# A change to a kernel

A Trainium2 kernel in raw Bass. Each change is traced through the code before it is run; then its result is given, and at the end why.

## The inputs

From the reference program:

~~~python
D_MODEL = 1024
BATCH = 1
SEQ = 512
DEPTH = 2
D_CONV = D_MODEL
CONV_WIDTH = 3
RET_HEADS = 4
RET_QK_DIM = 128
RET_V_DIM = 256
RET_QK = RET_HEADS * RET_QK_DIM
RET_V = RET_HEADS * RET_V_DIM
CHUNK = 128
ROPE_BASE = 10000.0
D_FF = 4 * D_MODEL
EPS = 1e-6
MAX_START = 1024
IN_SIZES = (D_CONV, D_CONV, D_CONV, RET_QK, RET_QK, RET_V, RET_V, D_MODEL, D_MODEL)
D_IN = 3 * D_CONV + 2 * RET_QK + 2 * RET_V + 2 * D_MODEL
DEPTH_2 = 1
MEM_LEN = 256
NSA_HEADS = 8
NSA_KV_HEADS = 2
NSA_HEAD_DIM = 64
NSA_REP = NSA_HEADS // NSA_KV_HEADS
CMP_BLOCK = 32
CMP_STRIDE = 16
SEL_BLOCK = 64
N_SELECT = 16
WINDOW = 512
Q_BLOCK = 128
NSA_WIDTH = NSA_HEADS * NSA_HEAD_DIM
KV_WIDTH = NSA_KV_HEADS * NSA_HEAD_DIM
GMLP_WIDTH = 256
GMLP_GROUPS = 4
GMLP_CHUNK = 128
CONV_WIDTH_2 = 256
CONV_TAPS = 31
MIX_WIDTH = NSA_WIDTH + GMLP_WIDTH + CONV_WIDTH_2
IN_WIDTH = sum(IN_SPLITS)
XATTN_HEADS = 4
XATTN_HEAD_DIM = D_MODEL // XATTN_HEADS
D_FF_2 = 2816
FFN_CONV_TAPS = 3
NEG_INF = -1e30
def setup_inputs(seed=0):
    out = dict(first_inputs(seed))
    for name, value in second_inputs(seed + 1).items():
        if name != "x":
            out[name + "_2"] = value
    return out
def setup_inputs(seed=0):
    import zlib
    import numpy as np
    out = dict(_drawn_inputs(seed))
    spreads = {}
    factors = {'ret_norm': 6.43,
     'mix_norm_g_2': 3.499,
     'gmlp_ln_g_2': 8.0,
     'gmlp_ln_b_2': 8.0,
     'gmlp_bs_2': 8.0,
     'conv_dw_b_2': 3.565,
     'conv_ln_g_2': 6.051,
     'conv_ln_b_2': 7.83,
     'mix_out_g_2': 3.609,
     'xattn_norm_g_2': 8.0,
     'mem_norm_g_2': 8.0,
     'ffn_norm_g_2': 4.938,
     'ffn_dw_b_2': 4.994,
     'final_norm_g_2': 2.913}
    for name, (base, spread) in spreads.items():
        noise = np.random.default_rng([zlib.crc32(name.encode()), seed]).standard_normal(out[name].shape)
        drawn = base * np.exp(spread * noise) if base else spread * noise
        out[name] = __import__('jax').numpy.asarray(drawn.astype(out[name].dtype))
    for name, factor in factors.items():
        out[name] = (out[name] * factor).astype(out[name].dtype)
    return out
~~~

## The kernel

This version passes the check below. Parts that the changes do not touch are left out, as marked.

~~~python
from contextlib import ExitStack
import numpy as np
import concourse.bass as bass
from concourse import mybir
F32 = mybir.dt.float32
F32R = mybir.dt.float32r
I32 = mybir.dt.int32
ALU = mybir.AluOpType
ACT = mybir.ActivationFunctionType
AX = mybir.AxisListType.X
P = 128
T = 512
D = 1024
KB = D // P
NC = T // P
LAYERS = 2
HEADS = 4
DV = 256
# ... lines 19 to 28 left out
UNITS = 152
LAYER_SPLITS = 72
# ... lines 31 to 37 left out
MEM = 256
# ... lines 39 to 75 left out
S_AT = [(0, 0), (1, 0), (2, 0), (1, S_COLS[1])]
P_AT = [sum(S_COLS[:j]) for j in range(NC)]
def layer_stack_kernel(nc, d, out):
    ctx = ExitStack()
    with ctx:
        def sb(name, shape, dt=F32):
            return ctx.enter_context(nc.sbuf_tensor(name, shape, dt))
        def sem(name):
            return ctx.enter_context(nc.semaphore(name))
        x = sb("x", [P, KB * T])
        raw = [sb(f"raw{i}", [P, KB, P]) for i in range(2)]
        wh = [sb(f"wh{i}", [P, KB, P], F32R) for i in range(4)]
        wl = [sb(f"wl{i}", [P, KB, P], F32R) for i in range(4)]
        with nc.sbuf_tensor("a_f32", [P, 2 * KB * T], F32) as a_f32:
            af = a_f32
        ah, al = sb("ah", [P, KB * T], F32R), sb("al", [P, KB * T], F32R)
# ... lines 92 to 97 left out
        d1, d2 = sb("d1", [P, KB * T]), sb("d2", [P, KB * T])
# ... lines 99 to 115 left out
        mv = sb("mv", [P, NC, 2])
# ... lines 117 to 122 left out
        mean_d = sb("mean_d", [P, P])
# ... lines 124 to 129 left out
        def columns(t, at, n):
            return t[:, at:at + n].rearrange("p (l k) -> p l k", k=KB)
# ... lines 132 to 139 left out
        acc, sq, rstd2 = d2[:, 0:T], d2[:, T:2 * T], d2[:, 2 * T:3 * T]
        cos_r, sin_r = d2[:, 3 * T:4 * T], d2[:, 4 * T:5 * T]
        p_dec = [d1[:, 1280 * i:1280 * (i + 1)] for i in range(2)]
        o_at = [(t[:, at:at + T], t[:, at + T:at + 2 * T]) for t, at in ((d2, 4 * T), (d2, 6 * T), (d1, 2560), (d1, 0))]
        o_sum = d1[:, 2560 + 2 * T:2560 + 3 * T]
# ... lines 145 to 152 left out
        cmp_w1 = [d1[:, i * 2048:(i + 1) * 2048].rearrange("p (n j) -> p n j", j=HD) for i in range(2)]
# ... lines 154 to 164 left out
        part_r = [d1[:, i * T:(i + 1) * T] for i in range(3)]
        part_acc = [d1[:, (3 + i) * T:(4 + i) * T] for i in range(3)]
        part_sq = [d1[:, 6 * T:7 * T], d1[:, 7 * T:8 * T], cf[:, 14 * T:15 * T], cf[:, 15 * T:16 * T]]
        part_x = [tmp2[:], tmp[0][:]]
        mem_vt = cf[:, 10 * T:14 * T]
        xq_t = [d1[:, f * T:(f + 1) * T] for f in range(KB)]
        x_p = bf[:, 0:2 * T].rearrange("p (c m) -> p c m", c=NC)
        x_pt = d2[:, 2 * T:4 * T].rearrange("p (m q) -> p m q", m=2)
        unit_ps = [ctx.enter_context(nc.psum_tensor(f"unit_ps{i}", [P, T], F32)) for i in range(2)]
        aux = ctx.enter_context(nc.psum_tensor("aux", [P, 4, T], F32))
        o_banks = ctx.enter_context(nc.psum_tensor("o_banks", [P, 2, T], F32))
        o_ps = [o_banks[:, i] for i in range(2)]
        stat_ps = aux[:, 3]
        v_ps = [[o_ps[0], o_ps[1], unit_ps[0][:], unit_ps[1][:]], [aux[:, c] for c in range(NC)]]
        ang = d2[:, 3 * T:4 * T]
        def two_k(t):
            return t[:].rearrange("p a b -> p (a b)").rearrange("p (k f) -> p k f", k=2)
        raw_in = [sem(f"raw_in{i}") for i in range(2)]
        w_hi, w_lo, mm, evac = sem("w_hi"), sem("w_lo"), sem("mm"), sem("evac")
        x_in = [sem(f"x_in{i}") for i in range(4)]
        vec_in, const_in, pos_in = sem("vec_in"), sem("const_in"), sem("pos_in")
        ones_set = sem("ones_set")
        in_src, in_hi, in_lo = sem("in_src"), sem("in_hi"), sem("in_lo")
# ... lines 188 to 194 stand in the diff
        o_sq_sum = sem("o_sq_sum")
        o_sq, var_done, o_std, y_done = sem("o_sq"), sem("var_done"), sem("o_std"), sem("y_done")
        vec2_in, c2_in, mem_in = sem("vec2_in"), sem("c2_in"), sem("mem_in")
        win_done, att_v, z_act, gate_tok = sem("win_done"), sem("att_v"), sem("z_act"), sem("gate_tok")
        z_tr, cmp_mm, cmp_gelu, cmp_out = sem("z_tr"), sem("cmp_mm"), sem("cmp_gelu"), sem("cmp_out")
        gm_tr, gm_var, gm_std, gm_ready, ws_ready, mix_mm, mixed = (sem("gm_tr"), sem("gm_var"), sem("gm_std"), sem("gm_ready"),
                                                             sem("ws_ready"), sem("mix_mm"), sem("mixed"))
        mem_sq, mem_rms, mem_scaled, mem_tr, mem_hi, mem_lo = (sem("mem_sq"), sem("mem_rms"), sem("mem_scaled"), sem("mem_tr"),
                                                               sem("mem_hi"), sem("mem_lo"))
        s_att, s_cmp, shift_att, shift_cmp = sem("s_att"), sem("s_cmp"), sem("shift_att"), sem("shift_cmp")
        exp_att, exp_cmp, p_ready, pc_ready = sem("exp_att"), sem("exp_cmp"), sem("p_ready"), sem("pc_ready")
        t_att, pt_ready, o_att, o_taken = sem("t_att"), sem("pt_ready"), sem("o_att"), sem("o_taken")
        cv_sum, cv_mean, cv_cen, cv_sq, cv_sqs, cv_var, cv_std, cv_n, cv_y = (sem(n) for n in (
            "cv_sum", "cv_mean", "cv_cen", "cv_sq", "cv_sqs", "cv_var", "cv_std", "cv_n", "cv_y"))
        part_src, part_sqd, part_sum, part_ms, part_std = (sem(n) for n in ("part_src", "part_sqd", "part_sum", "part_ms", "part_std"))
        src2 = sem("src2")
        mv_tr, mv_ready, gm_ms_out = sem("mv_tr"), sem("mv_ready"), sem("gm_ms_out")
        xs_mm, xs_shift, x_exp, xp_ready, xt_mm, xt_copy, xo_mm = (sem(n) for n in (
            "xs_mm", "xs_shift", "x_exp", "xp_ready", "xt_mm", "xt_copy", "xo_mm"))
        ffn_src, ffn_tap, ffn_pre, ffn_silu = sem("ffn_src"), sem("ffn_tap"), sem("ffn_pre"), sem("ffn_silu")
        gained, rstd_half, fin_x = sem("gained"), sem("rstd_half"), [sem(f"fin_x{i}") for i in range(2)]
        out_st = sem("out_st")
        dve_begun, pe_begun = sem("dve_begun"), sem("pe_begun")
        block = ctx.enter_context(nc.Block())
        def blk(t, f):
            return t[:, bass.ds(f * T, T)]
# ... lines 221 to 225 left out
        def _(sp):
            w_in = d["w_in"].rearrange("l (k p) f -> p (l k) f", p=P)
            w_sq = {n: d[n].rearrange("l (k p) f -> p (l k) f", p=P) for n in ("w_conv_out", "w_ret_out", "w_o", "w_up", "w_down")}
            x_src = d["x"].rearrange("(k p) t -> p k t", p=P)
            x_dst = x[:].rearrange("p (k t) -> p k t", k=KB)
            def load_x(i):
                sp.dma_start(x_dst[:, 2 * i:2 * i + 2], x_src[:, 2 * i:2 * i + 2]).then_inc(x_in[i], 16)
            for l in range(LAYERS):
                for f in range(KB):
                    if l or f > 1:
                        sp.wait_ge(w_lo, l * UNITS + VV + f + 1)
# ... lines 237 to 243 stand in the diff
                        u = l * UNITS + first + f
                        sp.wait_ge(w_lo, u + 1)
                        sp.dma_start(raw[j % 2][:], src[:, bass.ds(k0, KB), bass.ds(f * P + col, P)]).then_inc(raw_in[j % 2], 16)
                    units(sp, n, body)
                k_l = l * KB
                for first, col, n in ((QK, W_IN_COL[QK], 8), (CC, W_IN_COL[CC], 16), (CB, W_IN_COL[CB], 8), (G, W_IN_COL[G], 16)):
                    load(first, w_in, k_l, col, n)
                load(CONV, w_sq["w_conv_out"], k_l, 0)
# ... lines 252 to 260 left out
            sp.wait_ge(in_lo, LAYERS * LAYER_SPLITS)
# ... lines 262 to 270 left out
            for i, name in enumerate(("gmlp_ln_g", "gmlp_ln_b")):
# ... lines 272 to 275 left out
            def load2(u, src, col, n_col=P, k0=0, n_k=KB):
                sp.wait_ge(w_lo, u + 1)
                sp.dma_start(raw[u % 2][:, 0:n_k, 0:n_col], src[:, k0:k0 + n_k, col:col + n_col]).then_inc(raw_in[u % 2], 16)
            def load_units(u0, n, src, col, step=P):
                with sp.Fori(0, n // 4) as i:
                    for j in range(4):
                        u = u0 + j
                        sp.wait_ge(w_lo, i * 4 + (u + 1))
                        sp.dma_start(raw[u % 2][:], src[:, :, bass.ds(i * (4 * step) + (col + j * step), P)]).then_inc(raw_in[u % 2], 16)
            v2 = {n: d[n].rearrange("(k p) f -> p k f", p=P) for n in ("w_in_2", "w_out_2", "wq_2", "wk_2", "wv_2", "wo_2", "up_2", "down_2")}
            for f, col in enumerate(Z_COLS):
                load2(U2 + f, v2["w_in_2"], col)
# ... lines 288 to 293 left out
            def load_pairs(u0, b0, n):
                with sp.Fori(0, n // 2) as i:
                    for j in range(4):
                        u = u0 + j
                        sp.wait_ge(w_lo, i * 4 + (u + 1))
                        sp.dma_start(raw[u % 2][:], v2["up_2"][:, :, bass.ds(i * (2 * P) + ((j % 2) * F2 + (b0 + j // 2) * P), P)]).then_inc(raw_in[u % 2], 16)
            def load_down(u0, b0, n):
                with sp.Fori(0, 2) as i:
                    for j in range(4):
                        u = u0 + j
# ... lines 304 to 312 left out
        def _(pool):
            pool.memset(eps[:, 0:1], EPS)
            pool.memset(eps[:, 1:2], EPS * EPS)
            pool.memset(mean_d[:], 1.0 / D)
            pool.memset(mean_n[:], 1.0 / (NSA_HEADS * HD))
            pool.memset(mean_v[:], 1.0 / DV).then_inc(ones_set, 1)
            pool.sem_inc(w_lo, 2)
            def body(u, j):
                pool.wait_ge(w_hi, u + 1)
                pool.tensor_tensor(wl[j][:], raw[j % 2][:], wh[j][:].bitcast(F32), ALU.subtract).then_inc(w_lo, 1)
            units(pool, U_END // 4 * 4, body)
            for u in range(U_END // 4 * 4, U_END):
                body(u, u % 4)
            pool.wait_ge(gained, KB)
            pool.wait_ge(rstd_half, 1)
            for k in range(KB):
                early = x[:, k * T:k * T + T // 2]
                pool.tensor_tensor(early, early, rstd[:, 0:T // 2], ALU.mult).then_inc(fin_x[0], 1)
        @block.scalar
# ... lines 332 to 341 stand in the diff
            def split_norm(src, g, k):
                act.activation(blk(ah if g[0] == "a" else bh, k), src, ACT.Copy, scale=g[1]).then_inc(in_hi, 1)
                act.activation(sq, src, ACT.Square).then_inc(sq_done, 1)
            def first_split(k):
                act.wait_ge(x_in[k // 2], 16)
                act.activation(blk(ah, k), blk(x, k), ACT.Copy, scale=gains[:, 0, k:k + 1]).then_inc(in_hi, 1)
            def first_square(k):
                act.activation(blk(d1, k), blk(x, k), ACT.Square).then_inc(sq_done, 1)
            act.wait_ge(vec_in, 16)
# ... lines 351 to 369 left out
            act.wait_ge(ones_set, 1)
            def sqrt_ms(n, dst=rstd[:], src=stat_ps, bias=eps[:, 0:1]):
                act.wait_ge(ssq_mm, n)
                act.activation(dst, src, ACT.Sqrt, bias=bias).then_inc(std_done, 1)
            with act.Fori(0, LAYERS) as l:
                u0 = l * UNITS
                def ahead(first, f, j):
                    u = u0 + first + f
                    act.wait_ge(mm, u + 1)
                    split_w_in_loop(u, j)
                def split_w_in_loop(u, j):
                    act.wait_ge(raw_in[j % 2], (u - j % 2) * 8 + 16 * 3)
                    act.activation(wh[j][:], raw[j % 2][:], ACT.Copy).then_inc(w_hi, 1)
                def only_ahead(first, n=KB):
                    units(act, n, lambda f, j: ahead(first, f, j))
                def take_v(g):
                    for h in (2 * g, 2 * g + 1):
                        for c in range(NC):
                            act.activation(v_tok[:, c, h * DV:(h + 1) * DV], v_ps[g][c][:, (h % 2) * DV:(h % 2 + 1) * DV], ACT.Copy,
# ... lines 389 to 397 stand in the diff
                only_ahead(QK, 16)
                def conv_units(f, j):
                    ahead(CU, f, j)
                    act.wait_ge(evac, u0 + CU + f + 3)
                    act.activation(blk(d2, f), blk(d1, f), ACT.Copy, scale=conv_w[:, bass.ds(l * 3 + 2, 1), bass.ds(f, 1)].rearrange("p a b -> p (a b)")).then_inc(tap_done, 1)
                units(act, KB, conv_units)
                def hi_units(first, src0, dst, dst_from=None):
                    def body(f, j):
                        ahead(first, f, j)
                        act.wait_ge(in_src, l * LAYER_SRC + src0 + f + 1)
                        act.activation(blk(dst, f), tmp2[:], ACT.Copy).then_inc(in_hi, 1)
                    units(act, KB, body)
                hi_units(CB, 0, bh)
                for h in range(HEADS):
# ... lines 412 to 414 left out
                    for f in (2 * h, 2 * h + 1):
                        ahead(G, f, f % 4)
                        act.wait_ge(evac, u0 + G + f + 3)
# ... lines 418 to 426 left out
                def ga_units(f, j):
                    ahead(GA, f, j)
                    act.wait_ge(evac, u0 + GA + f + 3)
                    act.activation(blk(d1, f), tmp[j % 2][:], ACT.Sigmoid).then_inc(gate_done, 1)
                units(act, KB, ga_units)
                only_ahead(CONV)
                def gb_units(f, j):
                    ahead(GB, f, j)
                    act.wait_ge(evac, u0 + GB + f + 3)
                    act.activation(blk(cf, f), tmp[j % 2][:], ACT.Sigmoid).then_inc(gate_done, 1)
                    act.activation(blk(bh, f), blk(d2, f), ACT.Copy).then_inc(in_hi, 1)
                units(act, KB, gb_units)
                hi_units(RET, 8, ah)
                def norm_units(first, dst, gain):
                    def body(f, j):
                        ahead(first, f, j)
                        act.wait_ge(evac, u0 + first + f + 3)
# ... lines 444 to 447 left out
                hi_units(UP0, 16, ah)
                hi_units(UP1, 24, ch)
                only_ahead(DN0)
                hi_units(UP2, 32, ah)
# ... lines 452 to 455 left out
            sqrt_ms(LAYERS * 2 + 1, src=aux[:, 2], bias=eps[:, 1:2])
# ... lines 457 to 461 left out
            def loop_ahead(u0, n, body=None):
                with act.Fori(0, n // 4) as i:
                    for j in range(4):
                        u = u0 + j
# ... lines 466 to 468 left out
                        act.activation(wh[slot][:], raw[u % 2][:], ACT.Copy).then_inc(w_hi, 1)
# ... lines 470 to 479 left out
            def z_gate(f, func, dst, lanes=P):
                ahead2(U2 + f)
                act.wait_ge(evac, U2 + f + 3)
                act.activation(dst, tmp[f % 2][0:lanes], func).then_inc(z_act, 1)
# ... lines 484 to 489 left out
            for i in range(2):
                act.wait_ge(cmp_mm, 2 * i + 2)
                for g in range(2):
                    lanes = slice(g * HD, g * HD + HD)
                    act.activation(cmp_hid[i][lanes], aux[lanes, 2 * i + g, 0:N_CMP], ACT.Gelu_apprx_tanh).then_inc(cmp_gelu, 1)
# ... lines 495 to 502 left out
            act.activation(mv[:, :, 1], mv[:, :, 1], ACT.Sqrt, bias=eps[:, 0:1]).then_inc(gm_std, 1)
# ... lines 504 to 516 left out
            def take_t(dst, src):
                act.wait_ge(t_att, pts[0] + 1)
                act.activation(dst, src, ACT.Copy).then_inc(pt_ready, 1)
# ... lines 520 to 561 left out
            for n, k in enumerate(PART_ORDER):
                if n == 3:
                    act.wait_ge(part_ms, 3)
                    act.activation(part_r[0], aux[:, 0], ACT.Sqrt, bias=eps[:, 0:1]).then_inc(part_std, 1)
                act.wait_ge(src2, n + 1)
                act.activation(blk(ah, k), part_x[n % 2], ACT.Copy).then_inc(in_hi, 1)
            for m in range(2):
                for half in range(2):
                    act.wait_ge(mv_tr, 2 * m + half + 1)
                    act.activation(mem_v[:, m, half * T:(half + 1) * T], aux[:, 1 + half] if m else o_ps[half], ACT.Copy).then_inc(mv_ready, 1)
            def norm_units2(first, gain, dst):
                def body(f, j):
                    act.wait_ge(evac, f + (first + 3))
                    act.activation(blk(dst, f), blk(x, f), ACT.Copy, scale=gains2[:, gain, bass.ds(f, 1)]).then_inc(in_hi, 1)
                    act.activation(sq, blk(x, f), ACT.Square).then_inc(sq_done, 1)
# ... lines 577 to 579 left out
            def x_exps(h):
                act.wait_ge(xs_shift, h + 1)
                s_x = aux[:, 2 * (h % 2):2 * (h % 2) + 2].rearrange("p b (c m) -> p (b c) m", m=MEM)
# ... lines 583 to 585 left out
            def x_turned(h):
                for m in range(2):
                    act.wait_ge(xt_mm, 2 * h + m + 1)
                    act.activation(x_pt[:, m], o_ps[m], ACT.Copy).then_inc(xt_copy, 1)
            def x_hi(h):
                for b in range(2):
                    act.wait_ge(xo_mm, 2 * h + b + 1)
                    act.activation(blk(ah, 2 * h + b), aux[:, 2 * (h % 2) + b], ACT.Copy).then_inc(in_hi, 1)
            for f in range(KB):
# ... lines 595 to 598 left out
                elif f >= 2:
# ... lines 600 to 608 left out
            def up_pairs(first, b0, n, dst):
                def tap(f, j):
                    return f
                with act.Fori(0, n // 2) as i:
                    for j in range(4):
# ... lines 614 to 616 left out
                        act.activation(wh[u % 4][:], raw[u % 2][:], ACT.Copy).then_inc(w_hi, 1)
# ... lines 618 to 624 left out
                        else:
                            act.wait_ge(ffn_src, i * 2 + (b0 + j // 2 + 1))
                            act.activation(blk(dst, i * 2 + j // 2), tmp2[:], ACT.Copy).then_inc(in_hi, 1)
            up_pairs(UPG[0], *GROUPS[0], ah)
            up_pairs(UPG[1], *GROUPS[1], bh)
            loop_ahead(DNG[0], KB)
            up_pairs(UPG[2], *GROUPS[2], ah)
            loop_ahead(DNG[1], KB)
            def last_units(f, j):
                act.wait_ge(evac, f + (DNG[2] + 3))
                act.activation(sq, blk(x, f), ACT.Square).then_inc(sq_done, 1)
                act.wait_ge(sq_done, LAYERS * 16 + 3 * KB + f + 1)
                act.activation(blk(x, f), blk(x, f), ACT.Copy, scale=gains2[:, 5, f:f + 1]).then_inc(gained, 1)
# ... lines 638 to 642 left out
        def _(dve):
            step = [0]
            def done(ins):
                step[0] = step[0] + 1
                ins.then_inc(dve_step, 1)
            def wait_step():
                dve.wait_ge(dve_step, step[0])
            dve.sem_inc(evac, 2)
            dve.sem_inc(qk_done, 1)
            def first_lo(k):
                dve.wait_ge(in_hi, k + 1)
                dve.scalar_tensor_tensor(out=blk(al, k), in0=blk(x, k), scalar=gains[:, 0, k:k + 1], in1=blk(ah, k).bitcast(F32),
                                         op0=ALU.mult, op1=ALU.subtract).then_inc(in_lo, 1)
# ... lines 656 to 691 stand in the diff
            done(dve.tensor_scalar(sin[64:128], sin[64:128], -1.0, None, ALU.mult))
            base = step[0]
            STEPS = 66
            with dve.Fori(0, LAYERS) as l:
                u0 = l * UNITS
                begun = l * STEPS + base
                step[0] = begun
                cnt = [0]
                def done_l(ins):
# ... lines 701 to 716 left out
                def unit_done(first, f):
                    dve.wait_ge(mm, u0 + first + f + 1)
                def norm_factor(n):
                    dve.wait_ge(std_done, n)
                    done_l(dve.reciprocal(rstd[:], rstd[:]))
                    wait_l()
                    dve.sem_inc(dve_begun, 1)
                norm_factor(l * 2 + 1)
                dve.sem_inc(evac, KB)
# ... lines 726 to 729 left out
                dve.tensor_reduce(rstd_tok[:], by_tok, AX, ALU.add).then_inc(tok_done, 1)
# ... lines 731 to 733 left out
                for h in range(HEADS):
                    head = v_tok[:, :, h * DV:(h + 1) * DV]
                    dve.wait_ge(v_out, l * 16 + (h + 1) * NC)
                    done_l(dve.tensor_scalar(v_sum[:, h], v_sum[:, h], -1.0 / DV, None, ALU.mult))
                    wait_l()
                    dve.tensor_tensor(head, head, v_sum[:, h].unsqueeze(2).broadcast_to([P, NC, DV]), ALU.add).then_inc(v_centred, 1)
                wait_l()
                dve.sem_inc(dve_begun, 1)
                def rope(f, j, step_done, step_wait):
                    ps = unit_ps[j % 2]
                    unit_done(QK, f)
                    dve.wait_ge(qk_done, l * KB + f + 1)
# ... lines 746 to 748 left out
                    dve.wait_ge(evac, u0 + QK + f + 3)
                    dve.tensor_tensor(blk(cf, f), tmp[0][:], tmp[1][:], ALU.add).then_inc(qk_done, 1)
                loop(KB, 0, rope)
                def c_units(f, j, step_done, step_wait):
                    unit_done(CC, f)
                    dve.tensor_tensor(blk(d1, f), unit_ps[j % 2][:], rstd2, ALU.mult).then_inc(evac, 1)
# ... lines 755 to 757 left out
                def u_units(f, j, step_done, step_wait):
                    unit_done(CU, f)
                    dve.tensor_tensor(blk(d1, f), unit_ps[j % 2][:], blk(d1, f), ALU.mult).then_inc(evac, 1)
                    dve.wait_ge(tap_done, l * KB + f + 1)
                    for shift, n in ((1, 1), (2, 0)):
                        into = d2[:, bass.ds(f * T + shift, T - shift)]
                        step_done(dve.scalar_tensor_tensor(out=into, in0=d1[:, bass.ds(f * T, T - shift)], scalar=tap(n, f), in1=into,
                                                           op0=ALU.mult, op1=ALU.add))
                        step_wait()
                loop(KB, 2, u_units)
                def split_lo(dst_h, dst_l, f, n):
                    dve.wait_ge(in_hi, l * LAYER_SPLITS + KB + n + f + 1)
                    dve.tensor_tensor(blk(dst_l, f), tmp2[:], blk(dst_h, f).bitcast(F32), ALU.subtract).then_inc(in_lo, 1)
                def b_units(f, j, step_done, step_wait):
                    unit_done(CB, f)
                    dve.tensor_tensor(tmp[0][:], unit_ps[j % 2][:], rstd[:], ALU.mult).then_inc(evac, 1)
                    dve.wait_ge(evac, u0 + CB + f + 3)
                    dve.wait_ge(in_lo, l * LAYER_SPLITS + KB + f)
# ... lines 776 to 782 left out
                def decay_scores(h):
# ... lines 784 to 786 left out
                    for n in range(NC):
                        bank, col = S_AT[n]
                        ins = dve.tensor_tensor(p_dec[h % 2][:, P_AT[n]:P_AT[n] + S_COLS[n]], aux[:, bank, col:col + S_COLS[n]],
# ... lines 790 to 795 left out
                def sum_squares(h):
                    dve.wait_ge(o_sq, l * KB + 2 * h + 2)
                    dve.tensor_tensor(tmp2[:], tmp2[:], tmp[0][:], ALU.add).then_inc(o_sq_sum, 1)
                def head_norm(h):
# ... lines 800 to 809 left out
                    for n in range(2):
                        f = 2 * h + n
                        wait_l()
                        ins = dve.tensor_tensor(blk(d2, f), o_at[h][n], blk(d2, f), ALU.mult)
# ... lines 814 to 828 left out
                def gate_units(first, n):
                    def body(f, j, step_done, step_wait):
# ... lines 831 to 833 left out
                        if first == GB:
                            dve.wait_ge(in_hi, l * LAYER_SPLITS + KB + 8 + f + 1)
                            dve.tensor_tensor(blk(bl, f), blk(d2, f), blk(bh, f).bitcast(F32), ALU.subtract).then_inc(in_lo, 1)
# ... lines 837 to 839 left out
                dve.sem_inc(dve_begun, 1)
# ... lines 841 to 1180 left out
            def part_lo(n):
                k = PART_ORDER[n]
                dve.wait_ge(in_hi, IL + n + 1)
# ... lines 1184 to 1192 left out
            def norm_product(first, gain, il, sq_n):
# ... lines 1194 to 1197 left out
                dve.sem_inc(dve_begun, 1)
                with dve.Fori(0, KB // 4) as i:
                    for j in range(4):
                        f = i * 4 + j
                        dve.wait_ge(mm, i * 4 + (first + j + 1))
                        dve.tensor_tensor(blk(x, f), unit_ps[(first + j) % 2][:], blk(x, f), ALU.add).then_inc(evac, 1)
                        dve.wait_ge(in_hi, i * 4 + (il + j + 1))
                        dve.scalar_tensor_tensor(out=blk(cl, f), in0=blk(x, f), scalar=gains2[:, gain, bass.ds(f, 1)],
                                                 in1=blk(ch, f).bitcast(F32), op0=ALU.mult, op1=ALU.subtract).then_inc(in_lo, 1)
                        dve.wait_ge(sq_done, i * 4 + (sq_n + j + 1))
                        dve.wait_ge(dve_step, i * 4 + (base + j))
                        dve.tensor_tensor(acc, acc, sq, ALU.add).then_inc(dve_step, 1)
# ... lines 1210 to 1213 left out
                dve.sem_inc(ssq_src, 1)
# ... lines 1215 to 1230 left out
            def x_lo(h):
                for b in range(2):
                    k = 2 * h + b
                    dve.wait_ge(in_hi, IL + k + 1)
# ... lines 1235 to 1251 left out
            def up_pairs(first, b0, n, dst_h, dst_l):
                go()
                base = count[id(dve_step)]
                dve.sem_inc(dve_begun, 1)
                with dve.Fori(0, n // 2) as i:
                    for j in range(4):
# ... lines 1258 to 1262 left out
                        dve.wait_ge(in_lo, i * 2 + (IL + pair))
                        dve.tensor_tensor(tmp[j % 2][:], unit_ps[u % 2][:], rstd[:], ALU.mult).then_inc(evac, 1)
                        dve.wait_ge(ffn_tap, i * 4 + (2 * b0 + j + 1))
                        for s_, w_, sem_ in ((1, 1, dve_step), (2, 0, dve_step if j % 2 else ffn_pre)):
                            into = part_r[j % 2][:, s_:T]
                            dve.scalar_tensor_tensor(out=into, in0=tmp[j % 2][:, 0:T - s_], scalar=ffn_taps[:, w_, bass.ds(b, 1)], in1=into,
                                                     op0=ALU.mult, op1=ALU.add).then_inc(sem_, 1)
                            if sem_ is dve_step:
                                used += 1
                                dve.wait_ge(dve_step, i * 6 + (base + used))
                        if j % 2:
                            dve.wait_ge(ffn_silu, i * 2 + (pair + 1))
                            dve.tensor_tensor(tmp2[:], part_r[0], part_r[1], ALU.mult).then_inc(ffn_src, 1)
                            dve.wait_ge(in_hi, i * 2 + (IL + pair + 1))
                            dve.tensor_tensor(blk(dst_l, i * 2 + j // 2), tmp2[:], blk(dst_h, i * 2 + j // 2).bitcast(F32), ALU.subtract).then_inc(in_lo, 1)
                count[id(evac)] += 2 * n
                count[id(in_lo)] += n
                count[id(dve_step)] += 3 * n
                last[0] = (in_lo, count[id(in_lo)])
            def down(first):
                go()
                dve.sem_inc(dve_begun, 1)
                with dve.Fori(0, KB // 4) as i:
                    for j in range(4):
# ... lines 1287 to 1290 left out
                        dve.tensor_tensor(blk(x, f), unit_ps[u % 2][:], blk(x, f), ALU.add).then_inc(evac, 1)
                count[id(evac)] += KB
                last[0] = (evac, count[id(evac)])
            up_pairs(UPG[0], *GROUPS[0], ah, al)
            up_pairs(UPG[1], *GROUPS[1], bh, bl)
            down(DNG[0])
            up_pairs(UPG[2], *GROUPS[2], ah, al)
            down(DNG[1])
            go()
            did(dve.memset(acc, 0.0))
            for f in range(KB):
# ... lines 1302 to 1304 left out
                did(dve.tensor_tensor(blk(x, f), unit_ps[u % 2][:], blk(x, f), ALU.add), evac)
                dve.wait_ge(sq_done, SQ + f + 1)
                go()
                did(dve.tensor_tensor(acc, acc, sq, ALU.add))
            go()
            dve.sem_inc(ssq_src, 1)
            dve.wait_ge(std_done, LAYERS * 2 + 5)
            for half in range(2):
                go()
                did(dve.reciprocal(rstd[:, half * T // 2:(half + 1) * T // 2], rstd[:, half * T // 2:(half + 1) * T // 2]), rstd_half)
            dve.wait_ge(gained, KB)
            for k in range(KB):
                late = x[:, k * T + T // 2:(k + 1) * T]
                mult(late, late, rstd[:, T // 2:], fin_x[1])
        @block.tensor
        def _(pe):
# ... lines 1321 to 1326 stand in the diff
                    u = u0 + first + f
                    pe.wait_ge(w_lo, u + 3)
                    pe.wait_ge(evac, u + 1)
                    for k in range(KB):
                        if ready is not None:
                            pe.wait_ge(in_lo, l * LAYER_SPLITS + (ready + k + 1))
                        for n, (w, v) in enumerate(((wh, x_hi), (wh, x_lo), (wl, x_hi))):
                            last = pe.matmul(unit_ps[j % 2][:], w[j][:, k], v[:, k * T:(k + 1) * T],
                                             start=(k == 0 and n == 0), stop=(k == KB - 1 and n == 2))
                    last.then_inc(mm, 1)
                def product(first, x_hi, x_lo, splits=None, n=KB):
                    units(pe, n, lambda f, j: unit(first, f, j, x_hi, x_lo, splits if j == 0 else None))
                def norm_product(n, first, x_hi, x_lo, splits):
                    unit(first, 0, 0, x_hi, x_lo, splits)
                    ssq(n)
                    for f in range(1, KB):
                        unit(first, f, f % 4, x_hi, x_lo)
                def v_unit(f):
# ... lines 1345 to 1372 stand in the diff
                product(CC, ah, al, n=24)
                def scores(h):
                    if h:
                        pe.wait_ge(p_done, l * HEADS + h)
                    for n in range(NC):
                        bank, col = S_AT[n]
                        last = pe.matmul(aux[:, bank, col:col + S_COLS[n]], cf[:, (HEADS + h) * T + n * P:(HEADS + h) * T + (n + 1) * P],
                                         cf[:, h * T + n * P:(h + 1) * T], start=True, stop=True)
                    last.then_inc(s_done, 1)
                def values(h):
# ... lines 1383 to 1386 left out
                    for b in range(2):
                        for n in range(NC):
                            col = h * DV + b * P
                            last = pe.matmul(o_ps[b][:, n * P:T], v_tok[:, n, col:col + P], p_dec[h % 2][:, P_AT[n]:P_AT[n] + S_COLS[n]],
# ... lines 1391 to 1395 left out
                pe.wait_ge(qk_done, l * KB + KB + 1)
                pe.wait_ge(v_out, l * 16 + 16)
                scores(0)
                for h in range(HEADS):
                    unit(G, 2 * h, 2 * h % 4, ah, al)
# ... lines 1401 to 1403 left out
                    unit(G, 2 * h + 1, (2 * h + 1) % 4, ah, al)
                    head_var(h)
                product(GA, ah, al)
                product(CONV, bh, bl, 8)
                product(GB, ah, al)
                product(RET, bh, bl, 16)
                product(WO, ah, al, 24)
                norm_product(l * 2 + 2, UP0, bh, bl, 32)
                product(UP1, bh, bl)
                product(DN0, ah, al, 40)
# ... lines 1414 to 1416 left out
                product(DN2, ah, al, 56)
                product(DN3, ch, cl, 64)
            IL = KB + LAYERS * LAYER_SPLITS
            def run(u, x_hi, x_lo, dst, n_k=KB, n=T, ready=None):
                pe.wait_ge(w_lo, u + 3)
                pe.wait_ge(evac, u + 1)
                for k in range(n_k):
                    if ready is not None:
                        pe.wait_ge(in_lo, ready + k + 1)
                    for q, (w, v) in enumerate(((wh, x_hi), (wh, x_lo), (wl, x_hi))):
                        last = pe.matmul(dst, w[u % 4][:, k], v[:, k * n:(k + 1) * n], start=(k == 0 and q == 0), stop=(k == n_k - 1 and q == 2))
                last.then_inc(mm, 1)
            def loop_units(first, n, x_hi, x_lo, n_k=KB, ready=None, order=None):
                order = order or range(n_k)
                with pe.Fori(0, n // 4) as i:
                    for j in range(4):
# ... lines 1433 to 1435 left out
                        for at, k in enumerate(order):
                            if ready is not None and j == 0:
                                pe.wait_ge(in_lo, ready + at + 1)
                            for q, (w, v) in enumerate(((wh, x_hi), (wh, x_lo), (wl, x_hi))):
                                last = pe.matmul(unit_ps[u % 2][:], w[u % 4][:, k], v[:, k * T:(k + 1) * T],
                                                 start=(at == 0 and q == 0), stop=(at == n_k - 1 and q == 2))
# ... lines 1442 to 1460 left out
            turn(aux[:, 0], tmp[1][:]).then_inc(z_tr, 1)
# ... lines 1462 to 1464 left out
            turn(aux[:, 1], tmp[1][:]).then_inc(z_tr, 1)
            for f in range(7, 12):
                z(f)
            pe.wait_ge(z_act, 3)
# ... lines 1469 to 1493 left out
            for k in range(KB):
                for c in range(2):
                    col = (k % 2) * MEM + c * P
# ... lines 1497 to 1500 left out
            pe.wait_ge(z_act, 7)
# ... lines 1502 to 1507 left out
            turn(aux[:, 2], gm_ws).then_inc(gm_tr, 1)
# ... lines 1509 to 1514 left out
            def mixer_norms(k):
                for step, ready, count, src, done in ((GM_STEP, part_src, 1, part_acc[1], part_ms), (CV_STEP, cv_sum, 1, part_acc[2], cv_mean),
                                                      (CV_STEP + 1, cv_sqs, 1, part_acc[2], cv_var), (CV_STEP + 3, part_src, 2, part_acc[2], part_ms)):
                    if k == step:
                        pe.wait_ge(ready, count)
                        pe.wait_ge(evac, MK + k + 2)
                        pe.matmul(unit_ps[0][:], mean_v[:], src, start=True, stop=True).then_inc(done, 1)
# ... lines 1522 to 1604 left out
            for m in range(2):
                for half in range(2):
                    dst = aux[:, 1 + half] if m else o_ps[half]
                    for q in range(4):
                        col = (half * 4 + q) * MEM + m * P
# ... lines 1610 to 1673 left out
        def _(sp):
# ... lines 1675 to 1739 left out
~~~

## The check

Each version is built for the chip and then run in the instruction-level simulator with its race detector on. The run must end, and the outputs must be finite and agree with the reference within bounds. A version can fail by a data race, a semaphore race, a deadlock, NaN or inf, wrong values, a read of memory that it has not written, or a refusal by the build. The simulator fills memory that was never written with NaN and refuses most reads of bytes that still belong to an earlier tile.

## Change 1, to the kernel above

~~~diff
--- before.py
+++ after.py
@@ -188,7 +188,7 @@
         sq_done, ssq_src, ssq_mm, std_done = sem("sq_done"), sem("ssq_src"), sem("ssq_mm"), sem("std_done")
         ang_done, trig_done = sem("ang_done"), sem("trig_done")
         dve_step = sem("dve_step")
-        qk_done, v_out, tok_done = sem("qk_done"), sem("v_out"), sem("tok_done")
+        qk_done, v_out, tok_done, table_in = sem("qk_done"), sem("v_out"), sem("tok_done"), sem("table_in")
         tap_done, gate_done = sem("tap_done"), sem("gate_done")
         s_done, p_done, pv_done, o_out = sem("s_done"), sem("p_done"), sem("pv_done"), sem("o_out")
         v_centred = sem("v_centred")
@@ -237,7 +237,7 @@
                     k, col = l * KB + f % 4 * 2, W_IN_COL[VV] + f // 4 * T
                     sp.dma_start(two_k(raw[f % 2]), w_in[:, k:k + 2, col:col + T]).then_inc(raw_in[f % 2], 16)
                     if l == 0 and f < 2:
-                        for i in ((1,), (2, 3))[f]:
+                        for i in ((), (2, 3))[f]:
                             load_x(i)
                 def load(first, src, k0, col, n=KB):
                     def body(f, j):
@@ -332,10 +332,13 @@
         def _(act):
             x_src = d["x"].rearrange("(k p) t -> p k t", p=P)
             x_dst = x[:].rearrange("p (k t) -> p k t", k=KB)
+            act.dma_start(x_dst[:, 0:2], x_src[:, 0:2]).then_inc(x_in[0], 16)
             act.dma_start(vectors1[:, 0:V1_END], d["vectors1"]).then_inc(vec_in, 16)
-            act.dma_start(x_dst[:, 0:2], x_src[:, 0:2]).then_inc(x_in[0], 16)
+            act.dma_start(x_dst[:, 2:4], x_src[:, 2:4]).then_inc(x_in[1], 16)
             act.dma_start(tmp2[:].bitcast(I32), d["positions"].to_broadcast([P, T])).then_inc(pos_in, 16)
             act.sem_inc(gate_done, 2)
+            act.wait_ge(ones_set, 1)
+            act.activation(mv[:, 0, 0:1], mean_d[:, 0:1], ACT.Copy).then_inc(table_in, 1)
             def split_w(u, j):
                 act.wait_ge(raw_in[j % 2], 16 * 1 + (u - j % 2) * 8)
                 act.activation(wh[j][:], raw[j % 2][:], ACT.Copy).then_inc(w_hi, 1)
@@ -389,9 +392,9 @@
                                            scale=rstd_tok[:, c:c + 1], accum_out=v_sum[:, h, c:c + 1]).then_inc(v_out, 1)
                 for f in range(KB):
                     ahead(VV, f, f % 4)
-                    if f == 2:
+                    if f == 3:
                         sqrt_ms(l * 2 + 1)
-                    elif f == 3:
+                    elif f == 4:
                         act.wait_ge(tok_done, l + 1)
                         take_v(0)
                 take_v(1)
@@ -656,36 +659,31 @@
             def angle(dst, src, s0, s1, op0, op1=None):
                 wait_step()
                 done(dve.tensor_scalar(dst, src, s0, s1, op0, op1) if op1 else dve.tensor_scalar(dst, src, s0, None, op0))
-            first_lo(0)
-            first_lo(1)
-            dve.wait_ge(ones_set, 1)
+            for k in range(KB):
+                first_lo(k)
+            for k in range(1, KB):
+                dve.wait_ge(sq_done, k + 1)
+                wait_step()
+                done(dve.tensor_tensor(acc, acc if k > 1 else blk(d1, 0), blk(d1, k), ALU.add))
+            wait_step()
+            dve.sem_inc(ssq_src, 1)
             dve.wait_ge(pos_in, 16)
             done(dve.tensor_copy(tmp[0][:], tmp2[:].bitcast(I32)))
             angle(tmp[1][:], tmp[0][:], inv_freq, None, ALU.mult)
             angle(tmp2[:], tmp[1][:], inv_turn, turn, ALU.mult, ALU.add)
             angle(tmp2[:], tmp2[:], float(ROUND), None, ALU.add)
             angle(tmp2[:], tmp2[:], float(-ROUND), None, ALU.add)
-            first_lo(2)
-            first_lo(3)
             src = tmp[1][:]
             for n_pi in (PI_1, PI_2, PI_3):
                 wait_step()
                 done(dve.scalar_tensor_tensor(out=ang, in0=tmp2[:], scalar=float(-n_pi), in1=src, op0=ALU.mult, op1=ALU.add))
                 src = ang
             angle(ang, ang, turn_pi, pi_under, ALU.add, ALU.min)
-            for k in range(4, KB):
-                first_lo(k)
             for dst, half in ((sin, slice(0, HD)), (cos, slice(HD, P))):
                 for lanes in (slice(0, HD), slice(HD, P)):
                     angle(dst[lanes], ang[half], -PI_UNDER, None, ALU.max)
             wait_step()
             dve.sem_inc(ang_done, 1)
-            for k in range(1, KB):
-                dve.wait_ge(sq_done, k + 1)
-                wait_step()
-                done(dve.tensor_tensor(acc, acc if k > 1 else blk(d1, 0), blk(d1, k), ALU.add))
-            wait_step()
-            dve.sem_inc(ssq_src, 1)
             done(dve.tensor_tensor(gains[:, 2 * LAYERS], gains2[:, 0], gains2[:, 6], ALU.mult))
             done(dve.tensor_tensor(gain_sq, gains2[:, 6], gains2[:, 6], ALU.mult))
             dve.wait_ge(trig_done, 2)
@@ -1321,6 +1319,9 @@
             def ssq(n, dst=stat_ps, src=acc):
                 pe.wait_ge(ssq_src, n)
                 pe.matmul(dst, mean_d[:], src, start=True, stop=True).then_inc(ssq_mm, 1)
+            pe.wait_ge(ones_set, 1)
+            for _ in range(18):
+                pe.matmul(aux[:, 0, 0:P], mean_d[:], mean_d[:], start=True, stop=True)
             with pe.Fori(0, LAYERS) as l:
                 u0 = l * UNITS
                 def unit(first, f, j, x_hi, x_lo, ready=None):
@@ -1345,28 +1346,30 @@
                     u, j, group = u0 + VV + f, f % 4, f // 4
                     pe.wait_ge(w_hi, u + 1)
                     k0 = f % 4 * 2
-                    for w, v in ((wh, ah), (wh, al), (wl, ah)):
-                        if w is wl:
+                    steps = [(w, v, k, c) for w, v in ((wh, ah), (wh, al), (wl, ah)) for k in range(2) for c in range(NC)]
+                    if f:
+                        steps.sort(key=lambda step: step[3])
+                    for at, (w, v, k, c) in enumerate(steps):
+                        if f == 0 and at == 2:
+                            pe.wait_ge(evac, u0 + 2)
+                        if f == 4 and (w, v, k, c) == (wh, ah, 0, NC - 1):
+                            pe.wait_ge(std_done, l * 2 + 1)
+                        if v is al:
+                            if group == 0 and (f == 0 or c == 0):
+                                pe.wait_ge(in_lo, l * LAYER_SPLITS + (k0 + k + 1))
+                        elif w is wh:
+                            if group == 0 and (f == 0 or c == 0):
+                                pe.wait_ge(in_hi, l * LAYER_SPLITS + (k0 + k + 1))
+                        elif k == 0 and c == 0:
                             pe.wait_ge(w_lo, u + 3)
-                        for k in range(2):
-                            if v is al and group == 0:
-                                pe.wait_ge(in_lo, l * LAYER_SPLITS + (k0 + k + 1))
-                            elif v is ah and w is wh and group == 0:
-                                pe.wait_ge(in_hi, l * LAYER_SPLITS + (k0 + k + 1))
-                            for c in range(NC):
-                                if f == 0 and k == 0 and c == 2 and w is wh and v is ah:
-                                    pe.wait_ge(evac, u0 + 2)
-                                at = (k0 + k) * T + c * P
-                                last = pe.matmul(v_ps[group][c], v[:, at:at + P], two_k(w[j])[:, k], start=(k0 + k == 0 and w is wh and v is ah),
-                                                 stop=(k0 + k == KB - 1 and w is wl))
+                        col = (k0 + k) * T + c * P
+                        last = pe.matmul(v_ps[group][c], v[:, col:col + P], two_k(w[j])[:, k], start=(k0 + k == 0 and w is wh and v is ah),
+                                         stop=(k0 + k == KB - 1 and w is wl))
                     last.then_inc(mm, 1)
-                for f in range(3):
+                for f in range(KB):
                     v_unit(f)
-                ssq(l * 2 + 1)
-                v_unit(3)
-                pe.wait_ge(std_done, l * 2 + 1)
-                for f in range(4, KB):
-                    v_unit(f)
+                    if f == 3:
+                        ssq(l * 2 + 1)
                 pe.wait_ge(v_out, l * 16 + 8)
                 pe.sem_inc(pe_begun, 1)
                 product(QK, ah, al)
~~~

### Trace

**Step 1. The hunks.**
- Names: adds the semaphore `table_in`.
- SP: `((), (2, 3))[f]`, so SP no longer loads x pair 1.
- ACT head: x pair 0 goes first, pair 1 goes on ACT with `x_in[1]`. Then come a `ones_set` wait and a Copy of `mean_d[:, 0:1]` into `mv[:, 0, 0:1]`.
- ACT loop: `sqrt_ms` moves from f 2 to 3, `take_v(0)` from 3 to 4.
- DVE preamble: all `first_lo` first, then the square sums and `ssq_src`, then the angles. The `ones_set` wait goes.
- PE: `ones_set` wait, 18 matmuls into `aux[:, 0, 0:P]`, a reordered `v_unit`, `ssq` after f = 3, and the `std_done` wait inside f = 4.

**Step 2. Are the x loads complete?** `load_x(i)` covers blocks 2i and 2i+1 on `x_in[i]`. ACT now moves `0:2` on `x_in[0]` and `2:4` on `x_in[1]`; SP moves pairs 2 and 3. Each semaphore gets one DMA and 16. `first_split(k)` waits `x_in[k // 2]` for 16, so k = 2 and 3 use `x_in[1]`. Every block has one writer and a full-count wait.

**Step 3. The small Copy.** `mean_d` is written by Pool's third memset; the fifth carries `ones_set`. ACT waits for 1 before reading. Pool has no wait before those memsets, so ACT cannot stall there. The operands are F32 [128,1] in SBUF on both sides. `mv` is its own allocation, and the printed reader of `mv[:, :, 1]` touches column 1, while this writes column 0. Could a later writer of `mv` race? The Trainium skill has ACT as strict FIFO. ACT's later `in_hi` increments, which DVE waits on before all layer work, follow the Copy. Nothing waits on `table_in`, so no count depends on it.

**Step 4. The removed `ones_set` wait on DVE.** It covered PE's `mean_d` read through `ssq_src`. PE now has its own `pe.wait_ge(ones_set, 1)` before its first use, and ACT has one before `eps`. DVE's moved lines read x, gains, ah, d1, d2, tmp and tmp2, none of which Pool's memsets write. The protection has a replacement for each engine that needs it in the printed lines.

**Step 5. DVE preamble counts.** Before the sums no `done` has run, so `step[0]` is 0 and the first `wait_step()` is a wait for 0, met at once. For k = 1: `sq_done >= 2`, acc = d1 block 0 + block 1, step 1. For k = 4: wait `sq_done` 5 and step 3. For k = 7: wait 8 and step 6, then step 7. Then `wait_step()` for 7 and `ssq_src` + 1, so acc has landed. The tensor_copy makes step 8, and each `angle` waits for its predecessor. The set of `done` calls is the same, so `base` is unchanged.
Overlaps: acc is d2 0:T, `ang` is d2 3T:4T. The angles run beside PE's read of acc and touch other bytes. tmp2 holds positions until `pos_in` is met. The data are sound.

**Step 6. Can the new preamble wait in a circle?** DVE now waits for all eight `sq_done` before raising `ang_done`. If ACT waited for `ang_done` ahead of its squares, both would stop. The ACT lines that call `first_square` and wait for `ang_done` are left out (351 to 369). The older order already required all eight `in_hi` before `ang_done`, which settles the splits but not the squares. No printed line shows a cycle, so this stays an open risk and not a finding.

**Step 7. Warm-up matmuls.** `aux[:, 0, 0:P]` is bank 0 of aux, F32, 128 columns, with start and stop both set. The operands are F32 as in `ssq`. No other engine touches aux at this point. The next PE writer of the bank is `v_unit(4)` with start true; the Trainium skill says such a first matmul clears the bits of the bank and overwrites. Matmuls complete in order on PE. No stale sum survives.

**Step 8. `v_unit` at f = 0.** It is unsorted: (wh, ah, 0, c) for c 0..3, then k 1, then al, then wl. `at == 2` is c = 2, the first touch of `unit_ps[0]`, where `evac >= u0 + 2` is waited as before. For l = 0 that is 2, given by DVE's first `sem_inc`. `in_hi` 1 and 2 precede k 0 and k 1, `in_lo` the same, and `w_lo` comes at the first wl step.

**Step 9. `v_unit` at f = 1, 3, 4, 7.** The stable sort by c gives, per bank, ah k0, k1, al k0, k1, wl k0, k1. At f = 1, c = 0: `in_hi` 3, 4, `in_lo` 3, 4, `w_lo` u+3; the other columns follow on the same queue. f = 3 reaches counts 7 and 8.
start is true only at k0 + k = 0 with wh and ah: f 0 and f 4, first in each bank. stop is at f 3 and f 7, at wl k 1, the last of each bank. The last matmul is still (wl, ah, 1, 3), so `mm` covers the whole unit and slots wh/wl are freed no earlier than before.

**Step 10. stat_ps against group 1.** `stat_ps` is aux bank 3, which is `v_ps[1][3]`. `ssq` follows f = 3. At f = 4 the first step of c = 3 is (wh, ah, 0, 3), where `pe.wait_ge(std_done, l * 2 + 1)` stands, ahead of the first write to that bank. ACT's Sqrt has then finished reading. Banks 0 to 2 begin earlier, but stat_ps is not in them. For l = 1 their layer 0 users precede the in-layer `evac` and `in_lo` waits of PE.

**Step 11. ACT against PE in the loop.** `ahead(VV, 3)` waits for unit 3; `sqrt_ms(1)` waits for `ssq_mm`, which PE issues after unit 3. PE's unit 4 needs the hi split that ACT made after unit 0, then std_done 1, given by that Sqrt. `ahead(VV, 4)` waits for unit 4, then ACT waits for `tok_done`, which DVE gives after std_done. `take_v(0)` reads o_ps and unit_ps, complete since unit 3; units 5 to 7 write aux only. Units 5 to 7 have splits made after units 1 to 3. PE then waits `v_out` 8 before reusing unit_ps in QK. In l = 1 the values are 3 for ssq and std, the same shape. The chain is acyclic.

**Step 12. Weighing.** No printed access lacks an order, and the arithmetic per bank keeps its terms. The riskiest new access is the c = 0..2 start of unit 4 before the Sqrt has read bank 3; it writes only banks 0 to 2, and the `std_done` wait at c = 3 stands ahead of the first write to bank 3. The remaining doubt is the unseen ACT order of squares and trig, which would appear as a hang. The forecast is a pass.

Verdict before the run: it passes the check (chance of passing: 83 in 100).

### Result

The version passed the check.

## Why change 1 passed

A near version failed with a data race:

~~~text
RaceCondition: Single-core race (core 0)
READ(tmp0) without proper synchronization with prior op WRITE(tmp0) which is Activation instruction #648, but this READ is only synchronized with Activation instructions through #643.
Prior Instruction I-4351 : ACT Activation wait:S[evac]>=315 out=[dt.float32@tmp0_set:[[512, 128], [1, 512]]] in=[dt.float32@tmp0_set:[[512, 128], [1, 512]], 0, 1, 0] func=ActivationFunctionType.Sigmoid  update:S[z_act]++1
[cut]
~~~

From that version to this one:

~~~diff
--- before.py
+++ after.py
@@ -189,5 +189,5 @@
         ang_done, trig_done = sem("ang_done"), sem("trig_done")
         dve_step = sem("dve_step")
-        qk_done, v_out, tok_done = sem("qk_done"), sem("v_out"), sem("tok_done")
+        qk_done, v_out, tok_done, table_in = sem("qk_done"), sem("v_out"), sem("tok_done"), sem("table_in")
         tap_done, gate_done = sem("tap_done"), sem("gate_done")
         s_done, p_done, pv_done, o_out = sem("s_done"), sem("p_done"), sem("pv_done"), sem("o_out")
@@ -339,5 +339,5 @@
             act.sem_inc(gate_done, 2)
             act.wait_ge(ones_set, 1)
-            act.activation(mv[:, 0, 0:1], mean_d[:, 0:1], ACT.Copy).then_inc(z_act, 1)
+            act.activation(mv[:, 0, 0:1], mean_d[:, 0:1], ACT.Copy).then_inc(table_in, 1)
             def split_w(u, j):
                 act.wait_ge(raw_in[j % 2], 16 * 1 + (u - j % 2) * 8)
~~~

The place where this change could most easily break is the completion semaphore of the added Copy from `mean_d[:, 0:1]` into `mv[:, 0, 0:1]`. The passing version gives it its own semaphore: `.then_inc(table_in, 1)`. No printed line waits on `table_in`, so the extra increment shifts no count.

The near version used `.then_inc(z_act, 1)`. `z_act` is counted in absolute values: `z_gate` adds 1 per activation, and PE waits at `pe.wait_ge(z_act, 3)` and `pe.wait_ge(z_act, 7)`. One early increment lets every such wait pass one activation too soon. The message fits: the prior write is an in-place Sigmoid on `tmp0` that updates `z_act` by 1, and the read of `tmp0` is synchronized only with Activation instructions through #643, while the write is #648. The reading instruction is cut, so which wait was met early is not named; likely a `z_act` wait before a read of `tmp[0]`. The rule, that a wait counts increments and not which instruction made them, comes from the code and agrees with the message.

The other large risk, group 1 overwriting `stat_ps`, is closed by `pe.wait_ge(std_done, l * 2 + 1)` ahead of group 1's first write to aux bank 3.

On a chip. No chip run of this version is shown, and a pass in the simulator leaves that open.

The trace in hindsight. The forecast was right. Step 3 decided the point that the near version exposes: "Nothing waits on `table_in`, so no count depends on it." Step 10 closed the bank 3 risk with the `std_done` wait at c = 3, and the counts of step 5 hold: seven sums make steps 1 to 7, the tensor_copy makes 8. Step 12 ranked the bank start as riskiest and did not weigh the semaphore choice.

One sentence of step 5 is worded backwards: `tmp2` is sure to hold the positions only once `pos_in` is met, and not until then; its conclusion stands, since the copy out of `tmp2` follows that wait. Step 6 rested on left-out ACT lines, where the squares and the `ang_done` wait stand; the pass settles in the simulator that no hang arises there. Step 3's claim on `mv` rested partly on unseen uses of it, and step 10's on unprinted layer 0 users of banks 0 to 2; the pass reports no race on either.

To carry over. When a change adds an instruction that signals, check whether any wait counts that semaphore in absolute values; one extra early increment lets each later wait pass one producer too soon.
